# Two-layer modulated transformer: pooling mixer, attention with sinks, Winograd feed-forward

A Trainium2 kernel in Tile, and a series of changes to it. Each change is traced through the code, then its result is given.

The kernel keeps the activations of 1024 prompt tokens and 8 x 16 sample tokens on chip in `xa`. An `AdaStream` named `first` fetches modulation weights, most of them into the tag `"ada"`, and multiplies them in units of `KT` = 8 muls, while a loop over `m` runs 16 mixing units that read the band differences in `Dl` and `Dl3`. For the sample tokens `hs` is transposed, `hs_band` writes `Dl3[:, :, NPC:]`, and `shift_diffs` adds the shift term there. Feed-forward, key/value and query passes and attention follow, with products split into high and low parts. All matmul results pass through eight PSUM slots of the tag `"ps"`, many short-lived tiles share the four slots of `"sg"`, and Tile orders the engines by the accesses in code order.

## The inputs

The reference program's inputs, by name, type and shape:

~~~text
x_prompt: float32 [1, 1024, 1024]
x_sample: float32 [8, 16, 1024]
c_prompt: float32 [1, 1024]
c_sample: float32 [8, 1024]
state_pool: float32 [1, 8, 15, 1024]
cache_k: float32 [8, 128, 4, 64]
cache_v: float32 [8, 128, 4, 64]
w_ada: float32 [2, 1024, 6144]
b_ada: float32 [2, 6144]
g_mix: float32 [2, 1024]
g_ffn: float32 [2, 1024]
w_pool: float32 [1, 4, 256, 256]
pool_scale: float32 [1, 1024]
w_q: float32 [1, 1024, 1024]
g_q: float32 [1, 64]
sinks: float32 [1, 16]
w_o: float32 [1, 1024, 1024]
g_kv: float32 [1024]
w_ada_kv: float32 [1024, 2048]
b_ada_kv: float32 [2048]
w_kv: float32 [1024, 512]
g_k: float32 [64]
w_ffn_in: float32 [2, 1024, 5632]
w_ffn_out: float32 [2, 2816, 1024]
~~~

## The kernel

This version passes the check below. Parts that the changes do not touch are left out, as marked.

~~~python
from collections import deque
from contextlib import ExitStack
import numpy as np
import concourse.bass as bass
import concourse.tile as tile
from concourse import mybir
from concourse._compat import with_exitstack
F32 = mybir.dt.float32
F32R = mybir.dt.float32r
I32 = mybir.dt.int32
AF = mybir.ActivationFunctionType
ALU = mybir.AluOpType
AX = mybir.AxisListType
PSUM = bass.MemoryType.PSUM
P = 128
D = 1024
KT = D // P
FF = 2816
NF = FF // P
SEQ = 1024
NB = 8
NS = 16
NTOK = SEQ + NB * NS
CW = 288
NCH = NTOK // CW
NTT = NTOK // P
NPC = SEQ - 3 * CW
PW = 2 * CW
NP = NF // 2
HIST = 15
EPS = 1e-6
MAGIC = 0x5F3759DF
# ... lines 33 to 70 left out
):
    nc = tc.nc
    cp = ctx.enter_context(tc.tile_pool(name="const", bufs=1))
    xp = ctx.enter_context(tc.tile_pool(name="x", bufs=1))
    wp = ctx.enter_context(tc.tile_pool(name="w", bufs=5))
    rp = ctx.enter_context(tc.tile_pool(name="raw", bufs=4))
    sp = ctx.enter_context(tc.tile_pool(name="small", bufs=4))
    pp = ctx.enter_context(tc.tile_pool(name="ps", bufs=8, space=PSUM))
    def psum(name):
        return pp.tile([P, 512], F32, name=name, tag="ps")
    ident = cp.tile([P, P], F32, name="ident")
    nc.scalar.dma_start(out=ident, in_=eye)
    ones = cp.tile([P, P], F32, name="ones")
    nc.vector.memset(ones, 1.0)
    onec = ones[:, 0:1]
    ada = [cp.tile([P, 6 * KT, 9], F32, name=f"ada{l}") for l in range(2)]
    ada_kv = cp.tile([P, 2 * KT, 9], F32, name="ada_kv")
    cT = cp.tile([P, KT, 32], F32, name="cT")
    p1 = cp.tile([P, 112], F32, name="p1")
    p2 = cp.tile([P, 64], F32, name="p2")
    gq8 = cp.tile([P, 1], F32, name="gq8")
    gqk8 = cp.tile([P, 1], F32, name="gqk8")
    nsink = cp.tile([P, 2, 4], F32, name="nsink")
    nsink_s = cp.tile([P, 2], F32, name="nsink_s")
    sink = cp.tile([P, 2, 4], F32, name="sink")
    sink_s = cp.tile([P, 2], F32, name="sink_s")
    rb1 = cp.tile([P, NTOK], F32, name="rb1")
    xa = xp.tile([P, KT, NTOK], F32, name="xa")
# ... lines 99 to 103 left out
    def rsqrt(ssq, n, scale, name, table=False):
        v = sp.tile([P, n], F32, name=f"v_{name}", tag="rs_v", bufs=3)
        y = sp.tile([P, n], F32, name=f"y_{name}", tag="rs_y", bufs=3)
        t = sp.tile([P, n], F32, name=f"t_{name}", tag="rs_t", bufs=3)
# ... lines 108 to 124 left out
    def tick(n=1):
        for _ in range(n):
            if tasks:
                f = tasks.popleft()
                if f is not None:
                    f()
    def flush():
        while tasks:
            tick()
    def bcast_rows(rs, n, dst, name, keep=lambda i: i, half=False):
        ps = psum(f"bc_{name}")
        dg = sp.tile([P, 512], F32, name=f"dg_{name}", tag="sg", bufs=4).rearrange("p (i c) -> p i c", i=4)
# ... lines 137 to 142 left out
        if half:
            ps = psum(f"bd_{name}")
            dg = sp.tile([P, 512], F32, name=f"dh_{name}", tag="sg", bufs=4)[:, :64]
# ... lines 146 to 151 left out
    def load_raw(name, pairs, pinned=False):
        raw = rp.tile([P, 1024], F32, name=f"raw_{name}", tag="raw")
        for view, src in pairs(raw):
            dma = nc.sync.dma_start(out=view, in_=src)
            if pinned:
                pin(dma)
        return raw
    def split(src, name, pool=None, bufs=None, keep=lambda i: i):
        w = (pool or wp).tile([P, 2, 512], F32R, name=f"w_{name}", tag="w", bufs=bufs)
        keep(nc.scalar.copy(out=w[:, 0, :], in_=src))
        keep(nc.vector.tensor_tensor(out=w[:, 1, :], in0=src, in1=w[:, 0, :].bitcast(F32), op=ALU.subtract))
        return w
    def mm3(ps, w, h, first, last, onto=False):
        (wh, wl), (hh, hl) = w, h
        nc.tensor.matmul(ps, lhsT=wh, rhs=hh, start=first, stop=False, skip_group_check=onto)
        nc.tensor.matmul(ps, lhsT=wh, rhs=hl, start=False, stop=False, skip_group_check=onto)
        nc.tensor.matmul(ps, lhsT=wl, rhs=hh, start=False, stop=last, skip_group_check=onto)
    def per_batch(v):
        return v.unsqueeze(2).to_broadcast([P, NB, NS])
    def add_square(c, dt, sqs, first, eng=None):
        if first:
            nc.scalar.activation(out=sqs, in_=x[c][:, dt, :], func=AF.Square)
        else:
            t = sp.tile([P, 512], F32, name=f"sq_{c}_{dt}", tag="sg", bufs=4)[:, :CW]
            nc.scalar.activation(out=t, in_=x[c][:, dt, :], func=AF.Square)
            (eng or (nc.vector if dt > 3 else nc.gpsimd)).tensor_tensor(out=sqs, in0=sqs, in1=t, op=ALU.add)
    def x_update(c, dt, ps, gate, sqs=None, first=False, eng=None):
# ... lines 179 to 183 left out
        if c == 3:
            t = sp.tile([P, 512], F32, name=f"xs_{dt}", tag="sg", bufs=4)[:, :P]
# ... lines 186 to 193 left out
    def new_sqs(part, name):
        t = sp.tile([P, PW], F32, name=f"sqs_{name}{part}", tag="sqs", bufs=2)
        return t, {2 * part + i: t[:, i * CW : (i + 1) * CW] for i in range(2)}
    def norm_tasks(part, sqs, name, wait=1, table=True, keep=lambda i: i):
        box = []
        def rows():
            ps = psum(f"ssq_{name}")
            for i, o in enumerate((0, P, 2 * P, 3 * P, PW - P)):
                keep(nc.tensor.matmul(ps[:, i : i + 1], lhsT=sqs[:, o : o + P], rhs=onec, start=True, stop=True))
            with tc.high_priority():
                box.append(rsqrt(ps[:, 0:5], 5, 1.0 / D, name, table))
        def spread():
            with tc.high_priority():
                bcast_rows(box[0], 4, rb1[:, part * PW : (part + 1) * PW], name, keep, True)
        return [rows] + [None] * wait + [spread]
    def wino_tasks(part, H, place, temps, sh, sc, name):
        def steps(k):
            def new(what):
                pool, tag = temps(k)
                return pool.tile([P, CW], F32, name=f"{what}_{name}_{k}", tag=tag)
            def modulated(kk, i, what):
# ... lines 215 to 218 left out
                A, S = sc[:, kk, 0:1], sh[:, kk, 0:1]
# ... lines 220 to 234 left out
            def minus(what, p, q, eng=nc.vector):
                t = new(what)
                eng.tensor_tensor(out=t, in0=p, in1=q, op=ALU.subtract)
                return t
            def put(i, t, eng=nc.vector):
                h = H[(k, i)] = place(k, i, [P, 2, CW], f"hw_{name}_{k}_{i}")
                nc.scalar.copy(out=h[:, 0, :], in_=t)
                eng.tensor_tensor(out=h[:, 1, :], in0=t, in1=h[:, 0, :].bitcast(F32), op=ALU.subtract)
            b = {}
            def first():
                b[11] = modulated(k, 0, "b11")
                b[12] = modulated(k, 1, "b12")
                b["t1"] = minus("t1", b[12], b[11])
                put(0, b[11])
            def second():
                b[22] = modulated(k + 4, 1, "b22")
                b["t3"] = minus("t3", b[22], b[12], nc.gpsimd)
                b["t2"] = minus("t2", b[22], b["t1"])
                put(3, b["t1"])
            def third():
                put(1, b[22])
                put(4, b["t2"])
                b[21] = modulated(k + 4, 0, "b21")
                b["t4"] = minus("t4", b[21], b["t2"])
            def fourth():
                put(5, b["t3"], nc.gpsimd)
                put(2, b[21], nc.gpsimd)
                put(6, b["t4"])
            return [first, second, third, fourth]
        return [steps(k) for k in range(4)]
    def whole(ks):
        return [lambda fs=fs: run(fs) for fs in ks]
    def spaced(ks, n):
        return [f for fs in ks for f in fs + [None] * n]
    def run(fs):
        for f in fs:
            if f is not None:
                f()
# ... lines 273 to 304 left out
    class Ada:
        def __init__(self, src, bias, dst, c0, width, kk, pool, tag, bufs, gains, name, raws=()):
            self.src, self.bias, self.dst, self.c0, self.width, self.kk = src, bias, dst, c0, width, kk
            self.pool, self.tag, self.bufs, self.gains, self.name = pool, tag, bufs, gains, name
            self.k = self.kf = 0
            self.raws = raws
            self.got = deque()
        def fetch(self):
            kk, k = self.kk, self.kf
            if k in self.raws:
                t = rp.tile([P, 1024], F32, name=f"wa_{self.name}_{k}", tag="raw").unsqueeze(1)
            else:
                t = self.pool.tile([P, kk, self.width], F32, name=f"wa_{self.name}_{k}", tag=self.tag, bufs=self.bufs)
            nc.sync.dma_start(
                out=t,
                in_=self.src[k * P : (k + kk) * P, self.c0 : self.c0 + self.width].rearrange("(k p) c -> p k c", p=P),
            )
            self.got.append(t)
            self.kf += kk
        def mul(self):
# ... lines 325 to 336 left out
            if self.k == KT:
                self.s = sp.tile([P, 512], F32, name=f"adas_{self.name}", tag="sg", bufs=4)[:, :n]
# ... lines 339 to 359 left out
    class AdaStream:
        def __init__(self, units, depth, delay=False):
            self.delay, self.late = delay, deque()
            self.units, self.depth, self.nf, self.nm, self.total = units, depth, 0, 0, KT * len(units)
        def fetch(self):
            while self.nf < min(self.nm + self.depth, self.total):
                self.units[self.nf // KT].fetch()
                self.nf += 1
        def step(self, n=1):
            while self.late:
                self.late.popleft().finish()
            for _ in range(n):
                if self.nm == self.total:
                    return
                self.fetch()
                u = self.units[self.nm // KT]
                u.mul()
                self.nm += 1
                if self.nm % KT == 0:
                    if self.delay:
                        self.late.append(u)
                    else:
                        u.finish()
            self.fetch()
        def done(self):
            return self.nm == self.total and not self.late
    def grp(a, i):
        return a[:, i * KT : (i + 1) * KT, :]
    class Ffn:
        BEGUN = (("S1", 3), ("A11", 0), ("S2", 4), ("S3", 5))
        OPERAND = {"S1": 3, "A11": 0, "S2": 4, "S3": 5, "S4": 1, "A12": 2, "A22": 6}
        BLOCKS = (
# ... lines 392 to 394 left out
        SLOTS = 5
# ... lines 396 to 425 left out
        def add_out(self, blk):
            for q in range(2 * len(blk)):
                r = len(self.loads)
                self.loads.append(("o", blk, q))
                self.items += [("o0", r), ("o1", r)]
                self.ends.append(len(self.items) - 1)
# ... lines 432 to 444 left out
        def prep(self, n):
# ... lines 446 to 448 left out
            if op[0] == "o":
                nf = 2 * len(self.loads[r][1])
                v = self.raws[r].rearrange("p (f s c) -> p f s c", f=nf, s=2)[:, :, int(op[1]), :]
                w = wp.tile([P, 2, 512], F32R, name=f"w_{name}", tag="w")
# ... lines 453 to 457 left out
            else:
                v = sp.tile([P, 512], F32, name=f"s_{name}", tag="sg", bufs=4)
# ... lines 460 to 469 left out
            self.slots[n] = w
        def prefetch(self, n):
            while self.pos < min(n, len(self.items)):
                self.fetch()
                self.prep(self.pos)
                self.pos += 1
            self.fetch()
        def fetch(self):
            while self.rdone < len(self.ends) and self.ends[self.rdone] < self.pos:
                self.raws.pop(self.rdone, None)
                self.rdone += 1
            while self.rpos < min(self.rdone + 4, len(self.loads)):
                self.load(self.rpos)
                self.rpos += 1
        def take(self, n):
            self.prefetch(self.n + self.SLOTS)
            ws = [self.slots.pop(self.n + i) for i in range(n)]
            self.n += n
            return ws
        def mm(self, ps, w, k, h, first, last, onto=False):
            ks = slice(k * P, (k + 1) * P)
            mm3(ps[:, :CW], (w[:, 0, ks], w[:, 1, ks]), h, first, last, onto)
# ... lines 492 to 497 left out
        def wino(self, part, n, blk, H, gp, ep, a, side, mid, k0=0):
# ... lines 499 to 501 left out
            def bank(i, op):
                kind, p = kinds[i]
                banks[(i, op)] = ps = psum(f"pw{kind}{self.l}_{part}_{p}_{op}")
                return ps
            def mul(i, op, ps, first):
                (w,) = self.take(1)
                b = self.OPERAND[op]
                for k in range(4):
                    self.mm(ps, w, k, (H[(k, b)][:, 0, :], H[(k, b)][:, 1, :]), first and k == 0, k == 3, not first)
            def copied(i, op):
                kind, p = kinds[i]
                copies[(i, op)] = t = ep.tile([P, CW], F32, name=f"{op}_{kind}{self.l}_{part}_{p}", tag="e")
                nc.scalar.copy(out=t, in_=banks[(i, op)][:, :CW])
            def onto(i, op, t):
                u = read(i, op)
                nc.vector.tensor_tensor(out=u, in0=u, in1=t, op=ALU.add)
            def ready(i, op):
                if op == "S2":
                    onto(i, op, copies[(i, "A11")])
                copied(i, op)
            def summed(i, name, p1, p2, op=ALU.add):
                kind, p = kinds[i]
                t = ep.tile([P, CW], F32, name=f"{name}_{kind}{self.l}_{part}_{p}", tag="e")
                nc.vector.tensor_tensor(out=t, in0=p1, in1=p2, op=op)
                return t
            def put(i, c, f, t):
                kind, p = kinds[i]
                c = cs[c]
                if kind == "g":
                    if (p, c) not in gts:
                        gts[(p, c)] = gp.tile([P, 2, CW], F32, name=f"g{self.l}_{p}_{c}", tag="g", bufs=2)
# ... lines 533 to 538 left out
            def read(i, op):
                return banks[(i, op)][:, :CW]
            for i in range(len(kinds)):
# ... lines 542 to 554 left out
                for op, later in self.order(n == 0, i, len(kinds))[4 if begun else 0 :]:
# ... lines 556 to 578 left out
                    tick()
        def down(self, blk, a, order, sqs, both=False, done=None):
            nf = 2 * len(blk)
            nd = 4 // nf
# ... lines 583 to 598 left out
        def run(self, turn, part, H, ap, gp, ep, side=lambda: None, mid=None, last=None, order=None, done=None, k0=0):
            for n, blk in enumerate(self.BLOCKS[turn * self.l]):
                end = blk is self.BLOCKS[turn * self.l][-1]
                a = {}
                for p in blk:
                    t = ap[0].tile([P, 2, 2, 2, CW], F32R, name=f"aw{self.l}_{part}_{p}", tag=ap[1], bufs=2)
# ... lines 605 to 614 left out
    def rpool(name, bufs=1):
        return right.enter_context(tc.tile_pool(name=name, bufs=bufs, side="right", reuse_waits="tile"))
    def lpool(name, bufs=1):
        return left.enter_context(tc.tile_pool(name=name, bufs=bufs, reuse_waits="tile"))
    mxl, dlp, dls = rpool("mix"), rpool("dl"), rpool("dls")
    rdl, rx = ExitStack(), ExitStack()
    adp, bdp = (rdl.enter_context(tc.tile_pool(name=n, bufs=1, side="right", reuse_waits="tile")) for n in ("ada", "bands"))
    xrp = rx.enter_context(tc.tile_pool(name="xr", bufs=1, side="right", reuse_waits="tile"))
    cs = rp.tile([P, 1024], F32, name="cs", tag="raw")[0:32, :]
# ... lines 624 to 626 left out
    pr = rp.tile([P, 1024], F32, name="pr", tag="raw")
    pr1, pr2 = pr[:, 0:P], pr[:, P : 2 * P]
    bd = bdp.tile([P, 4, 160], F32, name="bd")
    bs = bdp.tile([P, 4, 256], F32, name="bs")
    b_main, b_first, b_new, b_old = bd[:, :, 0:144], bd[:, :, 144:160], bs[:, :, 0:128], bs[0:120, :, 128:256]
    sigma = dls.tile([P, 4, 16], F32, name="sigma")
    xr = []
    for tt in range(NTT):
        t = xrp.tile([P, D], F32, name=f"xr{tt}", tag="xr", bufs=9)
# ... lines 636 to 654 left out
    NAP = 8
    def ada0(i, *gains):
        return Ada(w_ada[0], p1[:, 0:48], ada[0], 1024 * i, 1024, 1, adp, "ada", NAP, gains, f"l0_{i}", (2, 5) if i in (1, 2) else ())
    def params():
        ps = psum("cT")
        for k in range(KT):
            nc.tensor.transpose(ps[:, k * 32 : (k + 1) * 32], cs[:, k * P : (k + 1) * P], ident[:32, :32])
        nc.vector.tensor_copy(out=cT.rearrange("p k r -> p (k r)"), in_=ps[:, :256])
# ... lines 663 to 670 left out
    Dl = dlp.tile([P, KT, 3 * CW], F32, name="Dl")
    Dl3 = dls.tile([P, KT, CW], F32, name="Dl3")
    over = dlp.tile([P, 2, KT, 16], F32, name="over")
    ssq0 = sp.tile([P, NTT], F32, name="ssq0", tag="ssq0", bufs=1)
# ... lines 675 to 733 left out
    def pool_load(i):
        t = mxl.tile([P, 1024], F32, name=f"pool{i}")
        src = w_pool[0, 2 * i : 2 * i + 2].rearrange("g (k p) c -> p (g k) c", p=P)
        nc.sync.dma_start(out=t.rearrange("p (g c) -> p g c", g=4), in_=src)
        return t
# ... lines 739 to 778 left out
    spr = adp.tile([P, 1, D], F32, name="spr", tag="ada", bufs=NAP)[:, 0]
    pin(nc.sync.dma_start(out=spr[0:120, :], in_=state_pool[0].rearrange("b r c -> (b r) c")))
    pin(nc.sync.dma_start(out=bs, in_=bands[:, :, 160:416]))
    pin(nc.sync.dma_start(out=sigma, in_=bands[:, :, 416:432]))
    first.step(4)
    for dt in range(KT):
        x_band(2, dt)
        if dt == 2:
            first.step(0)
    rx.close()
    ep = lpool("e0", 8)
    h0s = [(lpool("h0s0"), 12)]
    sh1, sc1, g1p = grp(ada[0], 0), grp(ada[0], 1), grp(ada[0], 2)
    def mix_in(c, gi):
        for dt in (2 * gi, 2 * gi + 1):
            dv = Dl3[:, dt, :NPC] if c == 3 else Dl[:, dt, c * CW : (c + 1) * CW]
            nc.scalar.activation(out=dv, in_=dv, func=AF.Copy, scale=sc1[:, dt, 0:1])
    def mix_mm(c, gi):
        wv = wpool[gi // 2].rearrange("p (g k c) -> p g k c", g=2, k=2)[:, gi % 2]
        out = []
        for i in range(2):
            dt = 2 * gi + i
            ps = psum(f"pm{dt}_{c}")
            for k in range(2):
                rhs = Dl3[:, 2 * gi + k, :] if c == 3 else Dl[:, 2 * gi + k, c * CW : (c + 1) * CW]
# ... lines 804 to 808 left out
    def hs_in():
        hp16 = mxl.tile([P, KT, 16], F32, name="hp16")
# ... lines 811 to 814 left out
        hs = mxl.tile([P, KT, P], F32, name="hs")
        hv = hs.rearrange("p k (b q) -> p k b q", b=NB)
        nc.gpsimd.tensor_tensor(
            out=hs, in0=xa[:, :, SEQ:], in1=rb1[:, SEQ:].unsqueeze(1).to_broadcast([P, KT, P]), op=ALU.mult
        )
        nc.vector.tensor_tensor(
            out=hv, in0=hv, in1=sc1[:, :, 1:9].unsqueeze(3).to_broadcast([P, KT, NB, NS]), op=ALU.mult
        )
        return hp16, hs
    def turned(hs, name, t):
        for half in range(2):
            ps = psum(f"{name}{half}")
            for i in range(4):
                nc.tensor.transpose(ps[:, i * P : (i + 1) * P], hs[:, half * 4 + i, :], ident)
            (nc.vector.tensor_copy if half else nc.scalar.copy)(out=t[:, half * 512 : (half + 1) * 512], in_=ps)
        return t
    def shift_diffs(g):
        t = sp.tile([P, 512], F32, name=f"sd{g}", tag="sg", bufs=4)[:, : 2 * P]
        t = t.rearrange("p (k b q) -> p k b q", k=2, b=NB)
        nc.vector.tensor_tensor(
            out=t, in0=sh1[:, 2 * g : 2 * g + 2, 1:9].unsqueeze(3).to_broadcast([P, 2, NB, NS]),
            in1=sigma[:, g, :].unsqueeze(1).unsqueeze(1).to_broadcast([P, 2, NB, NS]), op=ALU.mult,
        )
        v = Dl3[:, 2 * g : 2 * g + 2, NPC:].rearrange("p k (b q) -> p k b q", b=NB)
        nc.vector.tensor_tensor(out=v, in0=v, in1=t, op=ALU.add)
    def hs_band(pss, half):
        ps = psum(f"dls{half}")
        for i in range(4):
            dt = half * 4 + i
            ds = slice(dt * P, (dt + 1) * P)
            nc.tensor.matmul(ps[:, i * P : (i + 1) * P], lhsT=pss[:, ds], rhs=b_new[:, dt // 2, :], start=True, stop=False)
            nc.tensor.matmul(
                ps[:, i * P : (i + 1) * P], lhsT=spr[0:120, ds], rhs=b_old[:, dt // 2, :], start=False, stop=True
            )
        (nc.vector.tensor_copy if half else nc.scalar.copy)(
            out=Dl3[:, half * 4 : half * 4 + 4, NPC:], in_=ps.rearrange("p (i q) -> p i q", i=4)
        )
    def pool_out(hp16, hs):
        hv = hs.rearrange("p k (b q) -> p k b q", b=NB)
        nc.vector.tensor_tensor(
            out=hv, in0=hv, in1=sh1[:, :, 1:9].unsqueeze(3).to_broadcast([P, KT, NB, NS]), op=ALU.add
        )
        nc.vector.tensor_tensor(out=hp16, in0=hp16, in1=sh1[:, :, 0:1].to_broadcast([P, KT, 16]), op=ALU.add)
        t = turned(hs, "pss", rp.tile([P, D], F32, name="pss", tag="raw"))
        for b in range(NB):
            nc.sync.dma_start(out=pool_s[0, b], in_=t[b * NS + 1 : (b + 1) * NS, :])
        for i in range(2):
            pps = sp.tile([P, 512], F32, name=f"pps{i}", tag="sg", bufs=4)[0:16, :]
            ps = psum(f"pop{i}")
            for j in range(4):
                nc.tensor.transpose(ps[0:16, j * P : (j + 1) * P], hp16[:, 4 * i + j, :], ident)
            nc.scalar.copy(out=pps, in_=ps[0:16, :])
            nc.sync.dma_start(out=pool_p[0, 0, :, i * 512 : (i + 1) * 512], in_=pps[1:16, :])
    PUTS = (0, 3, 1, 4, 5, 2, 6)
    FREED = [7 * k + PUTS.index(b) for b in (3, 0, 4, 1, 2, 5, 6) for k in range(4)]
    def placer(slots, more, n_more):
        n = [0]
        def place(k, b, shape, name):
            i, n[0] = n[0], n[0] + 1
            if 28 <= i < 28 + n_more:
                pool = next(p for p, size in more if i - 28 < size)
                return pool.tile(shape, F32R, name=name, tag=f"m{i}")
# ... lines 877 to 879 left out
            for pool, size in slots:
                if i < size:
                    return pool.tile(shape, F32R, name=name, tag=tag)
                i -= size
        return place
    box = {}
    H0, H1 = [{}, {}], [{}, {}]
    more0 = []
    place0 = placer(h0s, more0, 13)
    wino0 = [
        wino_tasks(i, H0[i], place0, lambda k: (ep, "e"), grp(ada[0], 3), grp(ada[0], 4), f"0{i}") for i in range(2)
    ]
    def mix_unit(m, steps=0):
        c, gi = todo[m]
        if (c, gi) == (0, 0):
            box["sq"], by = new_sqs(c // 2, "m0")
            sqs.update(by)
        res = mix_mm(c, gi)
        first.step(steps)
        for n, (dt, ps) in enumerate(res):
            x_update(c, dt, ps, g1p, sqs[c] if c < 2 else None, gi == 0 and n == 0, (nc.gpsimd if dt < 6 else nc.vector) if c == 3 else None)
    STARTS = ((0, 10), (1, 12), (2, 14))
    warm_sqrt = sp.tile([P, 2], F32, name="warm_sqrt", tag="mx")
    mix_in(*todo[0])
    for m in range(16):
        if m == 4:
            nc.scalar.activation(out=warm_sqrt, in_=ones[:, 0:2], func=AF.Sqrt)
            f0.fetch()
        if m == 11:
            for g in range(4):
                shift_diffs(g)
        if m < 15:
            mix_in(*todo[m + 1])
        for k, when in STARTS:
            if m == when:
                while (k, 6) not in H0[0]:
                    tick()
                f0.start(0, H0[0], k)
        mix_unit(m, {1: 4, 3: 4, 8: 4, 9: 4}.get(m, 0))
        if m == 2:
            box["hs"] = hs_in()
        if m == 7:
            rows, spread = norm_tasks(0, box["sq"], "n1_0", 0)
            rows()
            first.step(8)
            spread()
            f0.prefetch(4)
            first.step(0)
            tasks.extend(whole(wino0[0]))
        if m == 8:
            t = adp.tile([P, 1, D], F32, name="hst", tag="ada", bufs=NAP)[:, 0]
            turned(box["hs"][1], "hst", t)
            hs_band(t, 0)
            hs_band(t, 1)
        if m == 9:
            rdl.close()
            h0s.append((lpool("h0s1"), 16))
        if m > 7:
            tick()
    pool_out(*box["hs"])
    right.close()
    def small_loads():
# ... lines 942 to 945 left out
        for g in range(2):
            src = sinks[0, 8 * g : 8 * g + 8].unsqueeze(1).to_broadcast([8, NS])
            pin(nc.sync.dma_start(out=sink_s[:, g : g + 1], in_=src))
        nc.vector.tensor_scalar(out=nsink, in0=sink, scalar1=-1.0, scalar2=None, op0=ALU.mult)
# ... lines 950 to 953 left out
    aux = auxp.enter_context(tc.tile_pool(name="aux", bufs=4, side="right", reuse_waits="tile"))
    def unit(w, bias, dst, q, gains, name):
        return Ada(w, bias, dst, 1024 * q, 1024, 1, aux, "ada", 4, gains, f"{name}_{q}")
    stream = AdaStream(
        [unit(w_ada[0], p1[:, 0:48], ada[0], 5, [], "l0")]
        + [unit(w_ada_kv, p1[:, 96:112], ada_kv, q, [(1, "scale", gkv)] if q == 1 else [], "kv") for q in range(2)]
        + [
            unit(
                w_ada[1], p1[:, 48:96], ada[1], q,
                {1: [(1, "scale", gmix[1])], 4: [(4, "scale", gffn[1])]}.get(q, []), "l1",
            )
            for q in range(6)
        ],
        4,
        True,
    )
    def square1(c, dt):
        if (c, dt) == (2, 0):
            box["sq"], by = new_sqs(1, "m0")
            sqs.update(by)
        add_square(c, dt, sqs[c], dt == 0)
    def norm1():
        tasks.extend(norm_tasks(1, box["sq"], "n1_1", 6) + [None] * 40 + spaced(wino0[1][:1], 0))
    tasks.extend([None] * 6 + [lambda c=c, dt=dt: square1(c, dt) for c in (2, 3) for dt in range(KT)] + [None, norm1])
    sides = [0]
    def side0():
# ... lines 980 to 983 left out
        sides[0] += 1
        if sides[0] in (3, 6) or sides[0] % 8 == 0 and sides[0] > 8:
            stream.step(4)
        if stream.done():
            auxp.close()
# ... lines 989 to 992 left out
    QORD = (0, 1, 2, 3, 4, 5, 6, 8, 7)
# ... lines 994 to 998 left out
    def pass_weight(pi, i):
        if pi == 0:
            src = w_kv[2 * i * P : (2 * i + 2) * P, :].rearrange("(k p) c -> p k c", p=P)
            keys = [(0, 2 * i), (0, 2 * i + 1)]
        else:
            src = w_q[0][i * P : (i + 1) * P, :].rearrange("p (k c) -> p k c", k=2)
            keys = [(1, i), (2, i)]
        raw = load_raw(f"p{pi}_{i}", lambda r: [(r.rearrange("p (k c) -> p k c", k=2), src)])
        for j, key in enumerate(keys):
            n, nsplit[0] = nsplit[0], nsplit[0] + 1
            pool = pools["w2"] if n % (NW2 + 5) < NW2 else wp
            pws[key] = split(
                raw[:, j * 512 : (j + 1) * 512], f"p{key[0]}_{key[1]}", pool,
                keep=tc.keep_in_program_order if pi else lambda i: i,
            )
    normed = set()
    def make_h(n):
# ... lines 1016 to 1019 left out
        h = pools["hp"].tile([P, 2, KT, P], F32R, name=f"hp_{nm}{tt}", tag="hp", bufs=2)
        t = pools["ht"].tile([P, KT, P], F32, name=f"ht_{nm}{tt}", tag="ht", bufs=2)
        h_tile(tt, sh, sc, h, t, f"{nm}{tt}")
        hts[n] = h
    def last0():
        left.close()
        pools["ht"], pools["hp"], pools["w2"] = lpool("ht"), lpool("hp"), lpool("w2", NW2)
        tasks.extend([None] * 0 + [lambda: pass_weight(0, 0), lambda: make_h(0), lambda: pass_weight(0, 1), lambda: make_h(1)])
        box["sq"], by = new_sqs(1, "f0")
        return by
    def square2(c, dt):
        if (c, dt) == (0, 0):
            sqs2.append(new_sqs(0, "f0"))
        add_square(c, dt, sqs2[0][1][c], dt == 0)
    def norm2(part):
        keep = tc.keep_in_program_order if part else lambda i: i
        sq = box["sq"] if part else sqs2[0][0]
        tasks.extend(
            [None] * (5 if part else 2) + norm_tasks(part, sq, f"n2_{part}", 2, True, keep) + [lambda: normed.add(part)]
        )
    def mid0():
        flush()
        tasks.extend([None] * 2 + spaced(wino0[1][2:], 2))
    sqs2 = []
    f0.run(0, 0, H0[0], (a0, "a"), g0, ep, side0, mid0, k0=len(STARTS))
    tasks.extend(
        [None] * 20 + [lambda c=c, dt=dt: square2(c, dt) for c in (0, 1) for dt in range(KT)] + [None, lambda: norm2(0)]
    )
    f0.run(1, 1, H0[1], (a0, "a"), g0, ep, last=last0, done=lambda c, n: norm2(1) if (c, n) == (2, KT) else None)
    right.close()
    QA = 5 * P
    a1, qb = rpool("a1"), ExitStack()
    qA = [a1.tile([P, 4, QA], F32, name=f"qA{g}", tag="a", bufs=2) for g in range(2)]
    qB = qb.enter_context(tc.tile_pool(name="qB", bufs=1, side="right", reuse_waits="tile"))
    qB = qB.tile([P, 2, 4, NTOK - QA], F32, name="qB")
    def qT(g, o, n):
        return qA[g][:, :, o : o + n] if o < QA else qB[:, g, :, o - QA : o - QA + n]
    kvp = ExitStack()
    qp = kvp.enter_context(tc.tile_pool(name="kv", bufs=1, side="right", reuse_waits="tile"))
    kT = qp.tile([P, 2, NTOK], F32, name="kT")
    v = qp.tile([P, NTT, 256], F32, name="v")
    gkb = qp.tile([P, 64], F32, name="gkb")
    nc.sync.dma_start(out=gkb, in_=g_k.partition_broadcast(P))
    def kv_post(tt, ps):
        nc.scalar.copy(out=v[:, tt, :], in_=ps[:, 256:512])
        sq = sp.tile([P, 512], F32, name=f"sqk{tt}", tag="sg", bufs=4)
        nc.scalar.activation(out=sq[:, :256], in_=ps[:, :256], func=AF.Square)
        ss = sp.tile([P, 8], F32, name=f"ssk{tt}", tag="ssq", bufs=2)
        nc.vector.tensor_reduce(
            out=ss[:, :4], in_=sq[:, :256].rearrange("p (h d) -> p h d", h=4), axis=AX.X, op=ALU.add
        )
        rs = rsqrt(ss[:, :4], 4, 1.0 / 64, f"k{tt}", True)
        kn = sp.tile([P, 512], F32, name=f"kn{tt}", tag="sg", bufs=4)[:, :256].rearrange("p (h d) -> p h d", h=4)
        nc.vector.tensor_tensor(
            out=kn, in0=ps[:, :256].rearrange("p (h d) -> p h d", h=4),
            in1=rs.unsqueeze(2).to_broadcast([P, 4, 64]), op=ALU.mult,
        )
        if tt > 6:
            kg = sp.tile([P, 512], F32, name=f"kg{tt}", tag="sg", bufs=4)[:, :256].rearrange("p (h d) -> p h d", h=4)
            nc.vector.tensor_tensor(out=kg, in0=kn, in1=gkb.unsqueeze(1).to_broadcast([P, 4, 64]), op=ALU.mult)
        if tt == 7:
            nc.sync.dma_start(out=k_p[0].rearrange("t h d -> t (h d)"), in_=kg.rearrange("p h d -> p (h d)"))
            nc.sync.dma_start(out=v_p[0].rearrange("t h d -> t (h d)"), in_=v[:, 7, :])
        if tt == 8:
            for b in range(NB):
                nc.sync.dma_start(
                    out=k_s[b, 112:128].rearrange("t h d -> t (h d)"),
                    in_=kg[b * NS : (b + 1) * NS].rearrange("p h d -> p (h d)"),
                )
                nc.sync.dma_start(
                    out=v_s[b, 112:128].rearrange("t h d -> t (h d)"), in_=v[b * NS : (b + 1) * NS, 8, :]
                )
        return kn
    def kv_post2(tt, kn):
        pt = psum(f"kt{tt}")
        for g in range(2):
            nc.tensor.transpose(
                pt[:, g * P : (g + 1) * P], kn[:, 2 * g : 2 * g + 2, :].rearrange("p h d -> p (h d)"), ident
            )
        nc.scalar.activation(
            out=kT[:, :, tt * P : (tt + 1) * P], in_=pt[:, :256].rearrange("p (g t) -> p g t", g=2),
            func=AF.Copy, scale=gqk8,
        )
    warm_exp = sp.tile([P, 2], F32, name="warm_exp", tag="mx")
    def q_post(tt, pss):
        ss = sp.tile([P, 16], F32, name=f"ssq_{tt}", tag="ssq", bufs=2)
        for g, ps in enumerate(pss):
            sq = sp.tile([P, 512], F32, name=f"sqq{g}_{tt}", tag="sg", bufs=4)
            nc.scalar.activation(out=sq, in_=ps, func=AF.Square)
            nc.vector.tensor_reduce(
                out=ss[:, 8 * g : 8 * g + 8], in_=sq.rearrange("p (h d) -> p h d", h=8), axis=AX.X, op=ALU.add
            )
        i = QORD.index(tt)
        rs = rsqrt(ss, 16, 1.0 / 64, f"q_{tt}", i < 7)
        if i == 6:
            nc.scalar.activation(out=warm_exp, in_=rs[:, 0:2], func=AF.Exp, scale=0.0)
        qns = []
        for g, ps in enumerate(pss):
            qn = sp.tile([P, 512], F32, name=f"qn{g}_{tt}", tag="sg", bufs=4).rearrange("p (j a d) -> p j a d", j=4, a=2)
            nc.vector.tensor_tensor(
                out=qn.rearrange("p j a d -> p a j d"),
                in0=ps.rearrange("p (a j d) -> p a j d", a=2, j=4),
                in1=rs[:, 8 * g : 8 * g + 8].rearrange("p (a j) -> p a j", a=2).unsqueeze(3).to_broadcast([P, 2, 4, 64]),
                op=ALU.mult,
            )
            qns.append(qn)
        return qns
    def q_post2(g, tt, qn):
        pt = psum(f"qt{g}_{tt}")
        for j in range(4):
            nc.tensor.transpose(pt[:, j * P : (j + 1) * P], qn[:, j].rearrange("p a d -> p (a d)"), ident)
        nc.scalar.copy(out=qT(g, tt * P, P), in_=pt.rearrange("p (j t) -> p j t", j=4))
    for i in (2, 3):
        pass_weight(0, i)
    pend = deque()
    def pass_post(n):
        pi, tt = items[n]
        if pi == 0:
            kn = kv_post(tt, pqs[n][0])
            pend.append(lambda: kv_post2(tt, kn))
        else:
            qns = q_post(tt, pqs[n])
            pend.extend(lambda g=g: q_post2(g, tt, qns[g]) for g in range(2))
    def pass_mm(n, i):
        pi, tt = items[n]
        h = hts[n]
        for k in (2 * i, 2 * i + 1):
            for ps, wk in zip(pqs[n], [pws[(0, k)]] if pi == 0 else [pws[(1, k)], pws[(2, k)]]):
                nc.tensor.matmul(ps, lhsT=h[:, 0, k, :], rhs=wk[:, 0, :], start=(k == 0), stop=False)
                nc.tensor.matmul(ps, lhsT=h[:, 0, k, :], rhs=wk[:, 1, :], start=False, stop=False)
                nc.tensor.matmul(ps, lhsT=h[:, 1, k, :], rhs=wk[:, 0, :], start=False, stop=(k == KT - 1))
    kTs, qzs = {}, {}
    def sample_prep(g):
        if g == 0:
            tc.keep_in_program_order(nc.gpsimd.memset(pe, 0.0))
        kTs[g] = tp.tile([P, NB, P + NS], F32, name=f"kTs{g}", tag="kTs")
# ... lines 1156 to 1163 left out
        qzs[g] = tp.tile([P, NB, 2, 4, NS], F32, name=f"qzs{g}", tag="qzs")
# ... lines 1165 to 1170 left out
    def span(b, e):
        nk = 64 * min(3, 2 * b + e + 1)
        return 192 + 64 * e - nk, nk
    class Prompt:
        def __init__(self, g, b, jj, n):
            self.g, self.b, self.jj, self.n = g, b, jj, n
        def scores(self):
# ... lines 1178 to 1187 left out
            self.nm = nm = sp.tile([P, 2, 2], F32, name=f"nm{n}", tag="nm")
            self.den = den = sp.tile([P, 2, 2], F32, name=f"den{n}", tag="den")
            Ss = []
            for j in range(2):
                S = psum(f"S{n}_{j}").rearrange("p (e k) -> p e k", e=2)
# ... lines 1193 to 1199 left out
                mx = sp.tile([P, 2], F32, name=f"mx{n}_{j}", tag="mx")
# ... lines 1201 to 1217 left out
            self.es = es = sp.tile([P, 2, 2], F32, name=f"es{n}", tag="es")
# ... lines 1219 to 1233 left out
        def turn(self):
            n = self.n
            self.kbs = [1] if self.b == 0 else [0, 1]
            self.pT = pT = ptp.tile([P, 2, 2, 2, P], F32, name=f"pT{n}", tag="pT", bufs=3)
# ... lines 1238 to 1263 left out
    class Sample:
        def __init__(self, g, b2):
            self.g, self.b2 = g, b2
        def scores(self):
            g, b2 = self.g, self.b2
            self.nm = nm = sp.tile([P, 2], F32, name=f"nms{g}_{b2}", tag="nm")
            self.den = den = sp.tile([P, 2, 2], F32, name=f"dens{g}_{b2}", tag="den")
            S = psum(f"Ss{g}_{b2}").rearrange("p (e k) -> p e k", e=2)
# ... lines 1272 to 1277 left out
            mx = sp.tile([P, 2], F32, name=f"mxs{g}_{b2}", tag="mx")
# ... lines 1279 to 1291 left out
            self.es = es = sp.tile([P, 2], F32, name=f"ess{g}_{b2}", tag="es")
# ... lines 1293 to 1304 left out
        def turn(self):
            g, b2 = self.g, self.b2
            pt = psum(f"pts{g}_{b2}")
            for e in range(2):
                for kb in range(2):
                    i = 2 * e + kb
                    nc.tensor.transpose(
                        pt[:, i * P : (i + 1) * P], pe[:, 2 * b2 + e, kb * P : (kb + 1) * P], ident
                    )
            self.pT = ptp.tile([P, 2, 2, P], F32, name=f"pTs{g}_{b2}", tag="pT", bufs=3)
            nc.vector.tensor_copy(out=self.pT.rearrange("p e k q -> p (e k q)"), in_=pt)
        def values(self):
            g, b2 = self.g, self.b2
            po = psum(f"pos{g}_{b2}")
            for e in range(2):
                b = 2 * b2 + e
                for kb in range(2):
                    for a in range(2):
# ... lines 1323 to 1327 left out
                        )
            o = SEQ + 2 * b2 * NS
            nc.scalar.copy(
                out=qT(g, o, 2 * NS).rearrange("p j (b q) -> p b j q", b=2),
                in_=po[:, :P].rearrange("p (b j q) -> p b j q", b=2, j=4),
            )
# ... lines 1334 to 1342 left out
    def early_units():
        for i in range(3):
            t = rp.tile([P, 1024], F32, name=f"early{i}", tag="raw")
            tc.keep_in_program_order(nc.gpsimd.memset(t, 0.0))
            early.append(t.rearrange("p (a b c) -> p a b c", a=4, b=2) if i == 0 else t.rearrange("p (a b c) -> p a b c", a=2, b=2))
# ... lines 1348 to 1351 left out
    for n, (pi, tt) in enumerate(items):
        pqs[n] = [psum(f"pq{g}_{n}") for g in range(pi + 1)]
        while made <= n:
            make_h(made)
            made += 1
        for i in range(4):
            pass_mm(n, i)
            tick()
            if i > 0 and len(pend) > (n < NTT):
                pend.popleft()()
            if n == NTT - 1:
                pass_weight(1, nq)
                nq += 1
        if made < len(items):
            make_h(made)
            made += 1
        if n < len(items) - 1:
            pass_post(n)
        if n in (2, 3, 4, 5):
            pass_weight(1, nq)
            nq += 1
        if n == len(items) - 4:
            early_units()
        if n == len(items) - 2:
            units[0].scores()
            units[1].scores()
            units[0].soft()
    last = len(items) - 1
    pin(nc.sync.dma_start(out=k_s[:, 0:112], in_=cache_k[:, NS:, :, :]))
    pin(nc.sync.dma_start(out=v_s[:, 0:112], in_=cache_v[:, NS:, :, :]))
    left.close()
    NPB = 3
    tp = lpool("attn0")
    qz = [tp.tile([P, 4, 2, P], F32, name="qz0")]
    pb = [tp.tile([P, 2, 2, 256], F32, name="pb0")]
    tp = lpool("attn1")
    pe = tp.tile([P, NB, 256], F32, name="pe")
    vc = tp.tile([P, NB, 256], F32, name="vc")
    tp = lpool("attn2")
    qz.append(tp.tile([P, 4, 2, P], F32, name="qz1"))
    pb.append(tp.tile([P, 2, 2, 256], F32, name="pb1"))
    ptp = lpool("attn3")
    tp = lpool("attn4")
    pb.append(tp.tile([P, 2, 2, 256], F32, name="pb2"))
# ... lines 1396 to 1398 left out
    ck = [wp.tile([P, 4, 256], F32, name=f"ck{i}", tag="w") for i in range(2)]
    for i in range(2):
        nc.sync.dma_start(out=ck[i], in_=ckv[:, 4 * i : 4 * i + 4])
    nc.sync.dma_start(out=vc, in_=cache_v.rearrange("b t h d -> t b (h d)"))
    nu = len(units)
    wo = w_o[0].rearrange("(g a j d) c -> a d g j c", g=2, a=2, j=4)
    wos, wraws = {}, {}
# ... lines 1406 to 1419 left out
    def wo_split(n):
        raw = wraws.pop(n)
        for j in range(2):
            pool = w3 if 2 * n + j in (5, 6, 7, 8, 9, 15, 20, 21, 22, 23) else wp
            wos[2 * n + j] = split(raw[:, j * 512 : (j + 1) * 512], f"wo{2 * n + j}", pool)
# ... lines 1425 to 1459 left out
    w3 = oes.enter_context(tc.tile_pool(name="w3", bufs=5, reuse_waits="tile"))
    osp = oes.enter_context(tc.tile_pool(name="os", bufs=1, reuse_waits="tile"))
# ... lines 1462 to 1473 left out
    ):
# ... lines 1475 to 1479 left out
        for i in range(4):
# ... lines 1481 to 1483 left out
            if (c, turn, i) == (3, 0, 0):
                t = [rp.tile([P, 2, CW], F32R, name=f"os_first{kk}", tag="raw") for kk in range(2)]
# ... lines 1486 to 1495 left out
            else:
                t = osp.tile([P, 2, 2, CW], F32R, name=f"os{turn}_{c}_{i}", tag="os", bufs=5)
# ... lines 1498 to 1533 left out
    def square3(c, dt):
        if (c, dt) == (0, 0):
            box["sq"], by = new_sqs(0, "m1")
            sqs1.update(by)
        add_square(c, dt, sqs1[c], dt == 0)
    def norm3():
        tasks.extendleft(reversed(norm_tasks(0, box["sq"], "n3_0", 6)))
# ... lines 1541 to 1543 left out
    def y_part(tt, k0, n):
        if k0 % 4 == 0:
            if tt < 3 and k0:
                ys[tt] = rp.tile([P, 1024], F32, name=f"y{tt}_{k0}", tag="raw")
            else:
                ys[tt] = sp.tile([P, 512], F32, name=f"y{tt}_{k0}", tag="sg", bufs=4)
# ... lines 1550 to 1556 left out
    def mid1():
        flush()
        tasks.extend([None] * 2 + spaced(wino1[0][2:], 2))
    f1.run(0, 1, H1[1], (a1, "a"), g1, ep, mid=mid1)
    def done1(c, k1):
        n = 2 if c == 0 and k1 > 4 else 4
        if k1 % n == 0:
            tasks.extend(lambda tt=tt: y_part(tt, k1 - n, n) for tt in ((0, 1, 2), (3, 4))[c])
# ... lines 1565 to 1569 left out
_INS = [
# ... lines 1571 to 1574 left out
_OUTS = [
# ... lines 1576 to 1596 left out
def kernel(**inputs):
# ... lines 1598 to 1603 left out
    for name in _INS:
        a = _np.ascontiguousarray(inputs[name])
        arrays[f"in_{name}_dram"] = a
        args.append(nc.dram_tensor(f"in_{name}_dram", a.shape, mybir.dt.from_np(a.dtype), kind="ExternalInput").ap())
    for i, shape in enumerate(_OUTS):
        args.append(nc.dram_tensor(f"out_{i}_dram", shape, F32, kind="ExternalOutput").ap())
# ... lines 1610 to 1614 left out
~~~

## The check

Each version is built for the chip and then run in the instruction-level simulator with its race detector on. The run must end, and the outputs must be finite and agree with the reference within bounds. A version can fail by a data race (a PSUM bank conflict among them), a semaphore race, a deadlock, NaN or inf, wrong values, a read of memory that it has not written, or a refusal by the build. The simulator fills memory that was never written with NaN and refuses most reads of bytes that still belong to an earlier tile. Tile gives a tile its slot at its first write; tiles of one tag take their slots in the order in which the code first writes them, while other ready work may be reordered; a deadlock over slots is found when the kernel is built.

## Change 1, to the kernel above

~~~diff
--- before.py
+++ after.py
@@ -921,16 +921,18 @@
         if m == 7:
             rows, spread = norm_tasks(0, box["sq"], "n1_0", 0)
             rows()
-            first.step(8)
+            first.step(4)
             spread()
-            f0.prefetch(4)
-            first.step(0)
-            tasks.extend(whole(wino0[0]))
-        if m == 8:
             t = adp.tile([P, 1, D], F32, name="hst", tag="ada", bufs=NAP)[:, 0]
             turned(box["hs"][1], "hst", t)
             hs_band(t, 0)
             hs_band(t, 1)
+            for g in range(4):
+                shift_diffs(g)
+            first.step(4)
+            f0.prefetch(4)
+            first.step(0)
+            tasks.extend(whole(wino0[0]))
         if m == 9:
             rdl.close()
             h0s.append((lpool("h0s1"), 16))
~~~

In `m == 7` `first.step(8)` becomes two `first.step(4)` calls, with `spread()`, the `hst` transposes, `hs_band` and four `shift_diffs` calls between them. Two things are to be checked: whether `hst` gets an `"ada"` slot with `spr` and the stream's fetched tiles still live, and whether the shift term is added to `Dl3[:, :, NPC:]` exactly once before `mix_mm` uses it.

After the first `first.step(4)` the unit in progress has four weights left, and up to four of the next are requested; with `spr` that is nine for eight `"ada"` slots, and `hst` is a tenth. The second `first.step(4)` continues a unit already begun. Its sum leaves only at `if self.k == KT`, so its next muls open no `"ps"` tile behind `dls0` and can run early. Two of them free the slots for the ninth tile and for `hst`. This place holds.

`shift_diffs` reads `sh1`, group 0 of `ada[0]`. `mix_in(*todo[0])` reads `sc1` and `mix_unit` at `m == 0` is handed `g1p`, so units 1 and 2 precede the loop. The loop's 24 muls make three units; the tick at `m == 8` runs `wino0[0]` on groups 3 and 4, so those are the first two.

`stream` makes group 5, so unit 0 is left for the muls at `m == 8` and `m == 9`. At `m == 7` `sh1` has no earlier writer to wait for, and the multiply into `sd0` reads unwritten `ada[0]`. The second addition at `m == 11` would come only later.

Verdict: it reads memory that it has not written, or goes out of bounds.

Result: the version read memory that it had not written, or went out of bounds.

~~~text
RuntimeError: Attempt to read data for sbuf tensor ada0_77 (id: 8) accessed memory that's uninitialized
~~~

## Change 2, to the kernel above

~~~diff
--- before.py
+++ after.py
@@ -828,6 +828,14 @@
                 nc.tensor.transpose(ps[:, i * P : (i + 1) * P], hs[:, half * 4 + i, :], ident)
             (nc.vector.tensor_copy if half else nc.scalar.copy)(out=t[:, half * 512 : (half + 1) * 512], in_=ps)
         return t
+    def turned_halves(hs):
+        for half in range(2):
+            ps = psum(f"hst{half}")
+            for i in range(4):
+                nc.tensor.transpose(ps[:, i * P : (i + 1) * P], hs[:, half * 4 + i, :], ident)
+            t = sp.tile([P, 512], F32, name=f"hst{half}", tag="sg", bufs=4)
+            nc.scalar.copy(out=t, in_=ps)
+            hs_band(t, half)
     def shift_diffs(g):
         t = sp.tile([P, 512], F32, name=f"sd{g}", tag="sg", bufs=4)[:, : 2 * P]
         t = t.rearrange("p (k b q) -> p k b q", k=2, b=NB)
@@ -842,7 +850,7 @@
         for i in range(4):
             dt = half * 4 + i
             ds = slice(dt * P, (dt + 1) * P)
-            nc.tensor.matmul(ps[:, i * P : (i + 1) * P], lhsT=pss[:, ds], rhs=b_new[:, dt // 2, :], start=True, stop=False)
+            nc.tensor.matmul(ps[:, i * P : (i + 1) * P], lhsT=pss[:, i * P : (i + 1) * P], rhs=b_new[:, dt // 2, :], start=True, stop=False)
             nc.tensor.matmul(
                 ps[:, i * P : (i + 1) * P], lhsT=spr[0:120, ds], rhs=b_old[:, dt // 2, :], start=False, stop=True
             )
@@ -921,16 +929,13 @@
         if m == 7:
             rows, spread = norm_tasks(0, box["sq"], "n1_0", 0)
             rows()
-            first.step(8)
+            first.step(4)
             spread()
+            turned_halves(box["hs"][1])
+            first.step(4)
             f0.prefetch(4)
             first.step(0)
             tasks.extend(whole(wino0[0]))
-        if m == 8:
-            t = adp.tile([P, 1, D], F32, name="hst", tag="ada", bufs=NAP)[:, 0]
-            turned(box["hs"][1], "hst", t)
-            hs_band(t, 0)
-            hs_band(t, 1)
         if m == 9:
             rdl.close()
             h0s.append((lpool("h0s1"), 16))
~~~

The transposed `hs` goes into two `"sg"` tiles instead of one `"ada"` tile, and `turned_halves` runs in `m == 7` between two `first.step(4)` calls. Two things are to be checked: whether every `"sg"` tile first written there finds a slot whose release needs no later `"sg"` tile, and whether `pss[:, i * P : (i + 1) * P]` pairs with the same `dt` as `spr[0:120, ds]`.

The muls at `m == 1` and `m == 3` complete a unit, and `step` begins by finishing whatever is in `self.late`. At `turned_halves` the next unit has four of eight muls, and an `adas` tile is taken only at `if self.k == KT`, so none is open. `dg` and `dh` belong to `bcast_rows`, called before, and a tile of `add_square` ends with its own add. `hst0` is written by `nc.scalar.copy` and last read by the matmuls of `hs_band(t, 0)`, whose other operands are `b_new`, `spr` and `b_old`; `hst1` has the same life with half 1. No release needs a later `"sg"` tile, so the four slots rotate. The tag `"ada"` no longer has `hst` in its queue, so `hs_band` can release `spr`.

Transpose `i` puts `hs[:, half * 4 + i, :]` into block `i` of a 512-wide tile, and the copy keeps its place. `hs_band` has `dt = half * 4 + i`, reads block `i` of the half and `ds` of the 1024-wide `spr`. For half 1 and `i` = 0 both mean `dt` 4, columns 0 to 127 and 512 to 639. The shift term still follows once, at `m == 11`.

Verdict: it passes the check.

Result: the version passed the check.

## Change 3, on top of change 2

~~~diff
--- before.py
+++ after.py
@@ -913,9 +913,6 @@
         if m == 4:
             nc.scalar.activation(out=warm_sqrt, in_=ones[:, 0:2], func=AF.Sqrt)
             f0.fetch()
-        if m == 11:
-            for g in range(4):
-                shift_diffs(g)
         if m < 15:
             mix_in(*todo[m + 1])
         for k, when in STARTS:
~~~

The loop at `m == 11` that called `shift_diffs` for the four groups is removed. Two things are to be checked: whether `Dl3[:, :, NPC:]` holds the `sh1` times `sigma` term when `mix_mm` reads it for `c == 3`, and whether that read is ordered after both `hs_band` copies into `Dl3`.

`hs_band` fills `Dl3[:, :, NPC:]`, columns 160 to 287, with the products of `b_new` and the transposed `hs` and of `b_old` and `spr`. `hs_in` builds `hs` from `xa`, `rb1` and `sc1[:, :, 1:9]`; no shift enters. `pool_out` does add `sh1` to `hs`, but only after the loop, for the stored state.

The product of `sh1` and `sigma` reached `Dl3` in `shift_diffs` alone, and its only calls stood at `m == 11`. Four groups of two planes, eight planes of `NB * NS` = 128 columns, now go without it. `mix_mm` with `c == 3` multiplies band sums of unshifted new rows, and `x_update` carries them into the sample tokens and what follows from them. A whole term is missing wherever `sigma` is not zero, far more than rounding, while the prompt columns of `Dl` and `Dl3[:, :, :NPC]` are untouched.

Both `hs_band` copies are written at `m == 7`, ahead of the removed step, which itself stood ahead of those reads. Tile orders each read after the copy before it in code, so the columns are written and finite, and only their values are wrong.

Verdict: it gives wrong values.

Result: the version gave wrong values.

~~~text
output 0 (1, 1024, 1024): relative error 2.415e-06 (under 2e-2 is asked for); farthest at (0, 1017, 211): -7.456096172332764 for -7.456250190734863
output 1 (8, 16, 1024): relative error 6.020e-02 (under 2e-2 is asked for); farthest at (4, 0, 1017): 6.648589611053467 for 3.3451576232910156
output 2 (1, 1, 15, 1024): relative error 2.726e-07 (under 2e-2 is asked for); farthest at (0, 0, 7, 7): -3.4941823482513428 for -3.494184732437134
output 3 (1, 128, 4, 64): relative error 2.082e-06 (under 2e-2 is asked for); farthest at (0, 113, 3, 13): -0.4817676246166229 for -0.4817565977573395
output 4 (1, 128, 4, 64): relative error 2.079e-06 (under 2e-2 is asked for); farthest at (0, 113, 1, 38): 0.45598360896110535 for 0.45597347617149353
[cut]
~~~

## Change 4, on top of change 2

~~~diff
--- before.py
+++ after.py
@@ -929,10 +929,12 @@
         if m == 7:
             rows, spread = norm_tasks(0, box["sq"], "n1_0", 0)
             rows()
-            first.step(4)
+            first.step(8)
             spread()
             turned_halves(box["hs"][1])
-            first.step(4)
+            for g in range(4):
+                shift_diffs(g)
+            first.step(0)
             f0.prefetch(4)
             first.step(0)
             tasks.extend(whole(wino0[0]))
~~~

In `m == 7` `first.step(8)` again runs whole before `spread()`, and `turned_halves` is followed by four `shift_diffs` calls and `first.step(0)`. Two things are to be checked: whether `Dl3[:, :, NPC:]` receives each group's shift term exactly once before `mix_mm` reads it, and whether the four `"sg"` slots can rotate through these tiles while any `adas` tile awaits its `finish`.

`shift_diffs` takes `in0=sh1[:, 2 * g : 2 * g + 2, 1:9]`, group 0 of `ada[0]`, which unit 0 of `first` produces. `mix_in(*todo[0])` reads `sc1` and `mix_unit` at `m == 0` gets `g1p`, so units 1 and 2 come before the loop. In it stand 4 + 4 muls at `m == 1` and `m == 3`, 8 at `m == 7`, and 4 + 4 at `m == 8` and `m == 9`: three units of `KT` = 8. The tick at `m == 8` starts `wino0[0]` on groups 3 and 4, and `stream` makes group 5, so unit 0 is the last.

At `m == 7` none of its muls is made. No earlier write orders the read, and the multiply into `sd0` meets `ada[0]` columns that were never written, which the simulator refuses. The calls kept at `m == 11` would add the term a second time, but they come later.

For `"sg"`, `adas` keeps at most one slot, until `first.step(0)`. `hst0` and `hst1` go free with their `hs_band` matmuls, and each `sd` tile with its own add, so three slots rotate. That place holds.

Verdict: it reads memory that it has not written, or goes out of bounds.

Result: the version read memory that it had not written, or went out of bounds.

~~~text
RuntimeError: Attempt to read data for sbuf tensor ada0_77 (id: 8) accessed memory that's uninitialized
~~~
